# Filler matmuls on the tensor engine during four waits: index scoring, key norms, sparse-attention logits and the output projection

A Trainium2 kernel in raw Bass, reviewed for correctness before it was run.

## The reference

~~~python
import math
import jax, jax.numpy as jnp
from jax import lax
import numpy as np
D_MODEL = 1024
BATCH = 1
SEQ = 512
DEPTH = 2
DEC_BATCH = 1
DEC_SEQ = 32
PAST_LEN = 256
CHUNK = 64
HEAD_DIM = 64
N_HEADS_A = 8
N_HEADS_B = 8
WIDTH_A = N_HEADS_A * HEAD_DIM
WIDTH_B = N_HEADS_B * HEAD_DIM
MIX_WIDTH = WIDTH_A + WIDTH_B
IDX_HEADS = 8
IDX_DIM = 64
TOPK_MAX = 256
Q_BLOCK = 128
N_BUCKETS = 32
T5_MAX_DISTANCE = 128
D_FF = 2816
CONV_WIDTH = 3
EPS = 1e-6
PROJ_SPLITS = (WIDTH_A, WIDTH_A, WIDTH_A, WIDTH_B, WIDTH_B, WIDTH_B, IDX_HEADS * IDX_DIM, IDX_DIM, IDX_HEADS)
PROJ_WIDTH = 3 * WIDTH_A + 3 * WIDTH_B + IDX_HEADS * IDX_DIM + IDX_DIM + IDX_HEADS
kernel_name = "hybrid_stickbreaking_dsa_convffn_step"
def rms_norm(x, g):
    xf = x.astype(jnp.float32)
    y = xf * lax.rsqrt(jnp.mean(xf * xf, axis=-1, keepdims=True) + EPS)
    return (y * g.astype(jnp.float32)).astype(x.dtype)
def split_cols(a, sizes):
    out, start = [], 0
    for s in sizes:
        out.append(a[..., start:start + s])
        start += s
    return out
def to_blocks(a, bs):
    B, T = a.shape[:2]
    return a.reshape((B, T // bs, bs) + a.shape[2:]).swapaxes(0, 1)
def from_blocks(a):
    a = a.swapaxes(0, 1)
    return a.reshape((a.shape[0], a.shape[1] * a.shape[2]) + a.shape[3:])
def t5_bucket(rel):
    half = N_BUCKETS // 2
    max_exact = half // 2
    base = jnp.where(rel > 0, half, 0)
    n = jnp.abs(rel)
    large = max_exact + (jnp.log(jnp.maximum(n, 1).astype(jnp.float32) / max_exact)
                         / math.log(T5_MAX_DISTANCE / max_exact) * (half - max_exact)).astype(jnp.int32)
    large = jnp.minimum(large, half - 1)
    return base + jnp.where(n < max_exact, n, large)
def stick_breaking(q, k, v, q_pos, k_pos):
    B, T, H, dh = q.shape
    bs = min(Q_BLOCK, T)
    scale = dh ** -0.5
    def block(args):
        qb, pb = args
        z = jnp.einsum('bqhd,bkhd->bhqk', qb, k).astype(jnp.float32) * scale
        causal = (k_pos[None, :] < pb[:, None])[None, None]
        log_beta = jax.nn.log_sigmoid(z)
        log_1mb = jnp.where(causal, jax.nn.log_sigmoid(-z), 0.0)
        between = lax.cumsum(log_1mb, axis=3, reverse=True) - log_1mb
        w = jnp.where(causal, jnp.exp(log_beta + between), 0.0)
        return jnp.einsum('bhqk,bkhd->bqhd', w.astype(v.dtype), v)
    out = lax.map(block, (to_blocks(q, bs), q_pos.reshape(T // bs, bs)))
    return from_blocks(out)
def indexed_sparse_attention(q, k, v, qi, ki, wi, q_pos, k_pos, rel_bias, top_k):
    B, T, H, dh = q.shape
    L = k.shape[1]
    bs = min(Q_BLOCK, T)
    kf = k.reshape(B, L, H * dh)
    vf = v.reshape(B, L, H * dh)
    gather = jax.vmap(lambda a, i: a[i])
    def block(args):
        qb, qib, wib, pb = args
        s = jax.nn.relu(jnp.einsum('bqhd,bkd->bqhk', qib, ki).astype(jnp.float32) * IDX_DIM ** -0.5)
        score = jnp.einsum('bqhk,bqh->bqk', s, wib.astype(jnp.float32) * IDX_HEADS ** -0.5)
        admissible = (k_pos[None, :] // CHUNK) <= (pb[:, None] // CHUNK)
        score = jnp.where(admissible[None], score, -jnp.inf)
        _, idx = lax.top_k(score, top_k)
        sel_pos = k_pos[idx]
        valid = (sel_pos // CHUNK) <= (pb[None, :, None] // CHUNK)
        ks = gather(kf, idx).reshape(B, bs, top_k, H, dh)
        vs = gather(vf, idx).reshape(B, bs, top_k, H, dh)
        logits = jnp.einsum('bqhd,bqkhd->bqhk', qb, ks).astype(jnp.float32) * dh ** -0.5
        bias = rel_bias[t5_bucket(sel_pos - pb[None, :, None])].astype(jnp.float32)
        logits = logits + jnp.swapaxes(bias, 2, 3)
        logits = jnp.where(valid[:, :, None, :], logits, -jnp.inf)
        p = jax.nn.softmax(logits, axis=-1)
        return jnp.einsum('bqhk,bqkhd->bqhd', p.astype(vs.dtype), vs)
    out = lax.map(block, (to_blocks(q, bs), to_blocks(qi, bs), to_blocks(wi, bs), q_pos.reshape(T // bs, bs)))
    return from_blocks(out)
def conv_ffn(h, conv_state, w_up, conv_w, conv_b, w_down):
    T = h.shape[1]
    u = h @ w_up
    ext = jnp.concatenate([conv_state, u], axis=1)
    c = conv_b
    for i in range(CONV_WIDTH):
        c = c + ext[:, i:i + T] * conv_w[i]
    a, g = jnp.split(c, 2, axis=-1)
    y = (jax.nn.silu(g) * a) @ w_down
    return y, ext[:, ext.shape[1] - (CONV_WIDTH - 1):]
def trunk_layer(x, q_pos, caches, top_k, rel_bias, norm1, w_in, q_norm, k_norm, w_out, norm2, w_up, conv_w, conv_b, w_down):
    B, T, _ = x.shape
    h = rms_norm(x, norm1)
    a_q, a_k, a_v, b_q, b_k, b_v, i_q, i_k, i_w = split_cols(h @ w_in, PROJ_SPLITS)
    a_q = a_q.reshape(B, T, N_HEADS_A, HEAD_DIM)
    a_k = a_k.reshape(B, T, N_HEADS_A, HEAD_DIM)
    a_v = a_v.reshape(B, T, N_HEADS_A, HEAD_DIM)
    b_q = rms_norm(b_q.reshape(B, T, N_HEADS_B, HEAD_DIM), q_norm)
    b_k = rms_norm(b_k.reshape(B, T, N_HEADS_B, HEAD_DIM), k_norm)
    b_v = b_v.reshape(B, T, N_HEADS_B, HEAD_DIM)
    i_q = i_q.reshape(B, T, IDX_HEADS, IDX_DIM)
    new_rows = (a_k, a_v, b_k, b_v, i_k)
    if caches is None:
        ka, va, kb, vb, ki = new_rows
        conv_state = jnp.zeros((B, CONV_WIDTH - 1, 2 * D_FF), x.dtype)
    else:
        ka, va, kb, vb, ki = [jnp.concatenate([c, r], axis=1) for c, r in zip(caches[:5], new_rows)]
        conv_state = caches[5]
    k_pos = jnp.arange(ka.shape[1], dtype=jnp.int32)
    o_a = stick_breaking(a_q, ka, va, q_pos, k_pos)
    o_b = indexed_sparse_attention(b_q, kb, vb, i_q, ki, i_w, q_pos, k_pos, rel_bias, top_k)
    x = x + jnp.concatenate([o_a.reshape(B, T, WIDTH_A), o_b.reshape(B, T, WIDTH_B)], axis=-1) @ w_out
    f, conv_new = conv_ffn(rms_norm(x, norm2), conv_state, w_up, conv_w, conv_b, w_down)
    return x + f, new_rows + (conv_new,)
def setup_inputs(seed: int = 0) -> dict:
    key = jax.random.key(seed)
    ks = jax.random.split(key, 20)
    f32 = jnp.float32
    nrm = lambda k, shape, s=1.0: jax.random.normal(k, shape, f32) * s
    return {
        "x_prompt": nrm(ks[0], (BATCH, SEQ, D_MODEL)),
        "x_sample": nrm(ks[1], (DEC_BATCH, DEC_SEQ, D_MODEL)),
        "cache_a_k": nrm(ks[2], (DEPTH, DEC_BATCH, PAST_LEN, N_HEADS_A, HEAD_DIM)),
        "cache_a_v": nrm(ks[3], (DEPTH, DEC_BATCH, PAST_LEN, N_HEADS_A, HEAD_DIM)),
        "cache_b_k": nrm(ks[4], (DEPTH, DEC_BATCH, PAST_LEN, N_HEADS_B, HEAD_DIM)),
        "cache_b_v": nrm(ks[5], (DEPTH, DEC_BATCH, PAST_LEN, N_HEADS_B, HEAD_DIM)),
        "cache_idx_k": nrm(ks[6], (DEPTH, DEC_BATCH, PAST_LEN, IDX_DIM)),
        "state_ffn_conv": nrm(ks[7], (DEPTH, DEC_BATCH, CONV_WIDTH - 1, 2 * D_FF)),
        "rel_bias": nrm(ks[8], (N_BUCKETS, N_HEADS_B), 0.5),
        "norm1": 1.0 + nrm(ks[9], (DEPTH, D_MODEL), 0.01),
        "w_in": nrm(ks[10], (DEPTH, D_MODEL, PROJ_WIDTH), D_MODEL ** -0.5),
        "q_norm": 1.0 + nrm(ks[11], (DEPTH, HEAD_DIM), 0.01),
        "k_norm": 1.0 + nrm(ks[12], (DEPTH, HEAD_DIM), 0.01),
        "w_out": nrm(ks[13], (DEPTH, MIX_WIDTH, D_MODEL), MIX_WIDTH ** -0.5),
        "norm2": 1.0 + nrm(ks[14], (DEPTH, D_MODEL), 0.01),
        "w_up": nrm(ks[15], (DEPTH, D_MODEL, 2 * D_FF), D_MODEL ** -0.5),
        "conv_w": nrm(ks[16], (DEPTH, CONV_WIDTH, 2 * D_FF), CONV_WIDTH ** -0.5),
        "conv_b": nrm(ks[17], (DEPTH, 2 * D_FF), 0.01),
        "w_down": nrm(ks[18], (DEPTH, D_FF, D_MODEL), D_FF ** -0.5),
    }
def reference(x_prompt, x_sample, cache_a_k, cache_a_v, cache_b_k, cache_b_v, cache_idx_k, state_ffn_conv,
              rel_bias, norm1, w_in, q_norm, k_norm, w_out, norm2, w_up, conv_w, conv_b, w_down):
    t_p = x_prompt.shape[1]
    t_s = x_sample.shape[1]
    past = cache_a_k.shape[2]
    pos_p = jnp.arange(t_p, dtype=jnp.int32)
    pos_s = past + jnp.arange(t_s, dtype=jnp.int32)
    topk_p = min(TOPK_MAX, t_p // 4)
    topk_s = min(TOPK_MAX, (past + t_s) // 4)
    yp, ys = x_prompt, x_sample
    p_states, s_states = [], []
    for l in range(DEPTH):
        lw = (rel_bias, norm1[l], w_in[l], q_norm[l], k_norm[l], w_out[l], norm2[l], w_up[l], conv_w[l], conv_b[l], w_down[l])
        yp, st_p = trunk_layer(yp, pos_p, None, topk_p, *lw)
        caches = (cache_a_k[l], cache_a_v[l], cache_b_k[l], cache_b_v[l], cache_idx_k[l], state_ffn_conv[l])
        ys, st_s = trunk_layer(ys, pos_s, caches, topk_s, *lw)
        p_states.append(st_p)
        s_states.append(st_s)
    stk = lambda sts, i: jnp.stack([s[i] for s in sts], axis=0)
    p_a_k, p_a_v, p_b_k, p_b_v, p_idx_k, p_conv = [stk(p_states, i) for i in range(6)]
    s_a_k, s_a_v, s_b_k, s_b_v, s_idx_k, s_conv = [stk(s_states, i) for i in range(6)]
    return (yp, ys, p_a_k, p_a_v, p_b_k, p_b_v, p_idx_k, p_conv, s_a_k, s_a_v, s_b_k, s_b_v, s_idx_k, s_conv)
_drawn_inputs = setup_inputs
def setup_inputs(seed=0):
    import zlib
    import numpy as np
    out = dict(_drawn_inputs(seed))
    spreads = {}
    factors = {'q_norm': 8.0, 'k_norm': 6.074, 'norm2': 3.924, 'conv_b': 4.445}
    for name, (base, spread) in spreads.items():
        noise = np.random.default_rng([zlib.crc32(name.encode()), seed]).standard_normal(out[name].shape)
        drawn = base * np.exp(spread * noise) if base else spread * noise
        out[name] = __import__('jax').numpy.asarray(drawn.astype(out[name].dtype))
    for name, factor in factors.items():
        out[name] = (out[name] * factor).astype(out[name].dtype)
    return out
~~~

## The kernel before

This version passed the check below.

Parts that the change does not touch are left out, as marked.

~~~python
from contextlib import ExitStack
import math
import numpy as np
import concourse.bass as bass
from concourse import mybir
F32 = mybir.dt.float32
F32R = mybir.dt.float32r
BF16 = mybir.dt.bfloat16
ALU = mybir.AluOpType
ACT = mybir.ActivationFunctionType
P = 128
DM, SEQ, DEPTH, DEC, PAST = 1024, 512, 2, 32, 256
CHUNK, HD, NH, IDX_HEADS = 64, 64, 8, 8
DFF = 2816
EPS = 1e-6
N_BUCKETS, T5_MAX = 32, 128
TOK = SEQ + DEC
HALF = TOK // 2
KT = DM // P
PAIRS = NH // 2
QB = SEQ // P
KS = PAST + DEC
SKB = 3
TOPK_P = min(256, SEQ // 4)
TOPK_S = min(256, (PAST + DEC) // 4)
FT = DFF // P
PARTS = [8, 8, FT - 16]
UFT = 2 * FT
BIG = float(2.0 ** 100)
OUTSIDE = -3.0e38
TAKEN = -3.35e38
TAKEN_MAX = -3.2e38
EARLY = 3
AHEAD = KT - 2
X_CHUNKS = 4
LINE = 640
REL0 = 511
ZCAP = 40.0
COLS = [SEQ - c * P for c in range(QB)]
WOFF = [sum((b + 1) * P for b in range(c)) for c in range(QB + 1)]
# ... lines 41 to 76 left out
B_TILES = [(2 * p + e, b) for p in range(PAIRS) for b in range(QB) for e in range(2)] + [("s", 0), ("s", 1)]
# ... lines 78 to 237 left out
def trunk(nc, io, out):
    units, steps = schedule()
    NU = len(units)
    unit_no = {u: n for n, u in enumerate(units)}
    RAW, SPLIT = 2, 2
# ... lines 243 to 265 left out
    with ctx:
        def sb(name, shape, dt=F32):
            return ctx.enter_context(nc.sbuf_tensor(name, shape, dt))
        def sem(name):
            return ctx.enter_context(nc.semaphore(name))
# ... lines 271 to 273 left out
        with ExitStack() as early:
            def eb(name, shape, dt=F32):
                return early.enter_context(nc.sbuf_tensor(name, shape, dt))
# ... lines 277 to 279 left out
        with ExitStack() as pro:
            x_nat = pro.enter_context(nc.sbuf_tensor("x_nat", [P, QB, DM], F32))
            xs_nat = pro.enter_context(nc.sbuf_tensor("xs_nat", [DEC, DM], F32))
# ... lines 283 to 306 left out
        with ExitStack() as same:
            work = same.enter_context(nc.sbuf_tensor("work", [P, WOFF[QB]], F32))
# ... lines 309 to 330 left out
        U = TOK + 4
# ... lines 332 to 336 left out
        g_ps = [ctx.enter_context(nc.psum_tensor(f"g_ps{i}", [P, 2, 512], F32)) for i in range(2)]
        a_pair = [ctx.enter_context(nc.psum_tensor(f"a_ps{i}", [P, 2, 512], F32)) for i in range(2)]
        a_ps = [a_pair[i // 2][:, i % 2, :] for i in range(4)]
        slots = g_ps + a_pair
        def gslot(l, key):
            return slots[slot_of[(l, key)]]
        line_dram = nc.dram_tensor("bias_line", (NH, LINE), F32, kind="Internal").ap()
        turns_dram = nc.dram_tensor("bias_turns", (NH, P, LINE), F32, kind="Internal").ap()
# ... lines 345 to 375 left out
        IB = QB + 1
# ... lines 377 to 431 left out
        def gview(l, key, parts=P):
            return gslot(l, key)[0:parts, :, 0:HALF]
        def halves(ap):
            return ap.rearrange("p (a b) -> p a b", a=2)
        def unit_shape(n):
            kind, i = units[n]
            if kind == "ik":
                return KT, HD + IDX_HEADS
            if kind == "wd":
                return PARTS[i // KT], P
            return KT, P
        def unit_source(l, n):
            kind, i = units[n]
            if kind in ("wo",):
                src = io["w_out"][l][:, i * P:(i + 1) * P]
            elif kind == "ua":
# ... lines 448 to 454 left out
            else:
                W = NH * HD
                at = {"aq": 0, "ak": W, "av": 2 * W, "bq": 3 * W, "bk": 4 * W, "bv": 5 * W, "iq": 6 * W, "ik": 7 * W}[kind]
                w = HD + IDX_HEADS if kind == "ik" else P
                src = io["w_in"][l][:, at + i * P:at + i * P + w]
            return src.rearrange("(k p) c -> p k c", p=P)
        q_use = [("iq", p) for p in range(PAIRS)] + [("aq", p) for p in range(PAIRS)] + [("bq", p) for p in range(PAIRS)]
        k_use = [("ik", 0)] + [("ak", p) for p in range(PAIRS)] + [("bk", p) for p in range(PAIRS)]
        def q_slot(kind, p):
            return q_use.index((kind, p)) % 2
# ... lines 465 to 468 left out
        def rows_source(kind, p):
            if kind in ("av", "bv"):
                return (nraw, vb)[p % 2][:]
            return k_t[:, k_slot(kind, p), :]
        def z_view(c):
            bank, off = [(0, 0), (1, 0), (2, 0), (1, COLS[1])][c]
            return a_ps[bank][:, off:off + COLS[c]]
        def w_view(t, c):
            off = [0, 512, 1024, 512 + COLS[1]][c]
            return t[:, off:off + COLS[c]]
        ZB = [(0, 512), (512, 512), (1024, 256)]
        SPLIT_W = [512, COLS[1], 256]
# ... lines 481 to 493 left out
        def pair_weights(w, e, c):
            if w == "b":
                return w_view((wts, work)[e], c)
            bank, off = [(0, 0), (1, 0), (2, 0), (1, COLS[1])][c]
            return a_wts(e, bank)[:, off:off + COLS[c]]
        def prob_f(j):
            return prob[:].rearrange("p a b -> p (a b)")[:, 0:TOK] if j % 2 == 0 else nraw[:]
# ... lines 501 to 520 left out
        def x_low(pool, j):
            pool.tensor_tensor(h_lo[:, j, :], prob_f(j), h_hi[:, j, :].bitcast(F32), ALU.subtract).then_inc(x_split.sem, 1)
        def freed(eng, l, key):
            eng.sem_inc(g_free[slot_of[(l, key)]].sem, 1)
        row_keys = [k for l, k in rows_out.nth if l == 0]
        def prev_rows(eng, l, kind, p):
            i = row_keys.index((kind, p) if kind != "ik" else ("ik",))
            if i:
                eng.wait_ge(rows_out.sem, rows_out.at(l, row_keys[i - 1]))
            else:
                if l:
                    eng.wait_ge(tail_out.sem, tail_out.last(l, "t"))
        def idx_blocks(half):
            return (range(1, 3), range(3, IB))[half]
        def idx_shape(b):
            return (b * P, (b + 1) * P, P) if b < QB else (SEQ, KS, DEC)
        def b_width(t):
            return KS if t[0] == "s" else (t[1] + 1) * P
        o_keys = [k for l, k in o_full.nth if l == 0]
        def o_high(j):
            return act_lo[:, (j + KT // 2) % KT, :]
        def f_place(f):
            part = 0
            while f >= PARTS[part]:
                f -= PARTS[part]
                part += 1
            return part, f
        def v_product(pe, l, w, p):
            if w == "b" or p == 0:
                pe.wait_ge(t_done.sem, t_done.at(l, ("T", w + "v", p if w == "b" else PAIRS - 1)))
            key = o_keys[o_keys.index((w, p)) - 1]
            if o_keys.index((w, p)):
                pe.wait_ge(o_out.sem, o_out.at(l, key))
            for c in range(QB):
                for e in range(2):
                    d = slice(e * HD, (e + 1) * HD)
                    mm = pe.matmul(a_ps[3][d, c * P:SEQ], v_nat[:, c, p * P + e * HD:p * P + (e + 1) * HD], pair_weights(w, e, c),
                                   start=(c == 0), stop=(c == QB - 1), skip_group_check=True)
            mm.then_inc(o_full.sem, 1)
        def sample_values(pe, w, at):
            for p in range(PAIRS):
                for kb in range(SKB):
                    r = P if kb < 2 else DEC
                    for e in range(2):
                        o = at(p, kb) + e * DEC
                        mm = pe.matmul(a_ps[3][e * HD:(e + 1) * HD, p * DEC:(p + 1) * DEC], vs_nat[w][0:r, kb, p * P + e * HD:p * P + (e + 1) * HD],
                                       wts[0:r, o:o + DEC], start=(kb == 0), stop=(kb == SKB - 1), skip_group_check=True)
            return mm
        def user_done(eng, l, kind, p):
            def w(e, key):
                eng.wait_ge(e.sem, e.at(l, key))
            if kind == "iq":
                w(i_full, (p, QB, 1))
            elif kind in ("aq", "ak"):
                w(az_full, 2 * p + 1)
                if kind == "ak":
                    w(g_full, ("T", kind, p))
            elif kind in ("bq", "bk"):
                w(bl_full, (2 * p + 1, QB - 1))
                if kind == "bk":
                    w(g_full, ("T", kind, p))
            else:
# ... lines 583 to 591 left out
        def topk_rounds(dve, l):
            prompt = [(P, score_of(b), excl[:, WOFF[b]:WOFF[b + 1]]) for b in range(1, QB)]
            sample = [(DEC, score_of(QB), excl_s[:])]
            if l:
# ... lines 596 to 599 left out
            for jobs, top in ((prompt, TOPK_P), (sample, TOPK_S)):
                for turn in range(top // 8):
# ... lines 602 to 607 left out
                    if turn < top // 8 - 1:
                        yield True
                for n, s, ex in jobs:
                    dve.tensor_scalar(ex, s, TAKEN_MAX, -BIG, ALU.is_gt, ALU.mult)
                dve.drain()
                dve.sem_inc(tk_done.sem, 1)
                yield True
        def o_evac(dve, l, w, h):
            dve.wait_ge(o_full.sem, o_full.at(l, (w, h)))
# ... lines 617 to 628 left out
        def _(sp):
# ... lines 630 to 640 left out
            for l, st in steps:
# ... lines 642 to 677 left out
                elif k == "LG":
                    sp.wait_ge(xg_done.sem, xg_done.at(l, ("X", 1, KT - 1)))
                    if l:
                        sp.wait_ge(r_done.sem, r_done.last(l, ("bk", PAIRS - 1)))
                    sp.dma_start(gains[:], io["gains"][l]).then_inc(gains_in.sem, 16)
                    sp.dma_start(qk_gain[:], io["qk_gain"][l]).then_inc(gains_in.sem, 16)
                elif k == "LK":
# ... lines 685 to 706 left out
                    sp.dma_start(vs_nat[w][:, 0:2, :], src).then_inc(vcache_in[w].sem, 16)
                elif k == "E" and st[1] == "ik":
                    sp.wait_ge(e_done.sem, e_done.at(l, st))
                    sp.dma_start(ik_t[HD:P, :], ik_t[0:HD, :]).then_inc(ikdup.sem, 16)
# ... lines 711 to 745 left out
        def _(act):
# ... lines 747 to 752 left out
            for l, st in steps:
# ... lines 754 to 762 left out
                elif k == "X":
# ... lines 764 to 772 left out
                    else:
                        act.wait_ge(gains_in.sem, gains_in.at(l, "g"))
                        act.wait_ge(x_new.sem, x_new.at(l, ("wo", j)))
                        act.wait_ge(g_full.sem, g_full.at(l, ("G", "bk", PAIRS - 1)))
                    if i >= 2:
                        act.wait_ge(x_split.sem, x_split.at(*x_order[i - 2]))
# ... lines 779 to 787 left out
                elif k == "Y":
                    act.wait_ge(v_done.sem, v_done.at(l, st[1:]))
                    if st[1:] == ("bq", 0):
                        act.wait_ge(g_full.sem, g_full.at(l, ("T", "bv", 1)))
                    act.activation(vb[:], va[:], ACT.Ln)
                    act.drain()
# ... lines 794 to 909 left out
                elif k == "QS":
                    pair = st[1]
                    act.wait_ge(r_done.sem, r_done.at(l, ("bq", pair)))
                    act.wait_ge(o_full.sem, o_full.at(l, ("a", "s")))
                    for e in range(2):
                        r = slice(e * HD, (e + 1) * HD)
                        act.activation(q_smp[r, pair, e, :], q_t[r, q_slot("bq", pair), SEQ:TOK], ACT.Copy)
                elif k == "E" and st[1] in ("ua", "ug"):
                    kind, f = st[1], st[2]
# ... lines 919 to 929 left out
                elif k == "F":
# ... lines 931 to 940 left out
                    if j == 0:
                        if part:
                            act.wait_ge(g_full.sem, g_full.at(l, ("G", "wd", part * KT - 1)))
                        else:
                            act.wait_ge(g_full.sem, g_full.at(l, ("G", "wo", KT - 1)))
                    for lo, src in ((0, cbuf["ua"][:, 0:SEQ]), (SEQ, cbuf["ua"][:, SEQ + 2:U - 2])):
                        ins = act.activation(act_hi[:, j, lo:lo + (SEQ if lo == 0 else DEC)], src, ACT.Copy)
                    ins.then_inc(a_hi.sem, 1)
                elif k == "tail":
                    act.wait_ge(g_full.sem, g_full.at(l, st))
                    act.wait_ge(rows_out.sem, rows_out.at(l, row_keys[-1]))
                    g = gslot(l, st)
                    ins = act.activation(tail_nat[:], g[0:UFT, 0, :].rearrange("p (a c) -> p a c", a=4), ACT.Copy)
                    act.drain()
                    freed(act, l, st)
                    act.sem_inc(tail_nat_done.sem, 1)
                elif k == "YT":
                    m = st[1]
                    cols = slice(m * P, (m + 1) * P)
                    g = gslot(l, st)
                    act.wait_ge(g_full.sem, g_full.at(l, st))
                    act.activation(y_rows[:, :, cols], g[:, 0, :].rearrange("p (t c) -> p t c", t=QB), ACT.Copy)
# ... lines 963 to 967 left out
        def _(pe):
            pe.wait_ge(pro_in, 112)
            for i in range(2):
                mm = pe.matmul(g_ps[0][0:NH, i, 0:LINE // 2], wts[0:N_BUCKETS, 0:NH], work[0:N_BUCKETS, i * LINE // 2:(i + 1) * LINE // 2], start=True, stop=True)
            mm.then_inc(pro_full, 1)
            for j in range(KT):
# ... lines 974 to 979 left out
                    pe.transpose(g[:, 0, t * P:(t + 1) * P], x_nat[:, t, j * P:(j + 1) * P], ident)
                pe.transpose(g[:, 1, 0:DEC], xs_nat[:, j * P:(j + 1) * P], ident[0:DEC, 0:DEC]).then_inc(pro_full, 1)
            for l, st in steps:
                k = st[0]
                if st[:3] in used:
                    g = gslot(l, st[:3])
                    if not (k == "G" and st[3] == 1):
                        slot = slot_of[(l, st[:3])]
                        mine = slot_uses[slot]
                        turn = mine.index((l, st[:3]))
                        first = wide_first[(l, slot)] == st[:3]
                        if slot == 2 and first:
                            pe.wait_ge(v_done.sem, v_done.at(l, ("R", 2)))
                        elif slot == 3 and first:
                            pe.wait_ge(o_out.sem, o_out.at(l, ("b", "s")))
                            pe.wait_ge(bt_out.sem, bt_out.at(l, ("s", 1)))
                        elif slot == 3 and turn == 0:
                            pe.wait_ge(pro_free, KT)
                        elif turn:
                            pe.wait_ge(g_free[slot].sem, g_free[slot].at(*mine[turn - 1]))
                if k == "G":
                    n = unit_no[(st[1], st[2])]
                    kind, i = units[n]
                    kt, c = unit_shape(n)
                    s = (l * NU + n) % SPLIT
                    if st[3] == 0:
                        pe.wait_ge(lo_done, l * NU + n + 1)
                    for j in range(st[3] * kt // 2, (st[3] + 1) * kt // 2):
                        xh, xl = h_hi[:, j, :], h_lo[:, j, :]
                        if kind == "ik":
                            pe.wait_ge(x_split.sem, x_split.at(l, ("X", 1, j)))
                        if (kind, i) == ("ua", 0):
                            pe.wait_ge(x_split.sem, x_split.at(l, ("X", 2, j)))
                        if kind == "wd":
                            xh, xl = act_hi[:, j, :], act_lo[:, j, :]
                            if i % KT == 0:
                                pe.wait_ge(a_lo.sem, a_lo.at(l, sum(PARTS[:i // KT]) + j))
                        if kind == "wo":
                            xh, xl = o_high(j), act_hi[:, j, :]
                            if i < 2:
                                pe.wait_ge(o_split.sem, o_split.at(l, j))
                        for a in range(2):
                            mov = slice(a * HALF, (a + 1) * HALF)
                            pe.matmul(g[0:c, a, 0:HALF], w_hi[:, s, j, 0:c], xh[:, mov], start=(j == 0), stop=False)
                            pe.matmul(g[0:c, a, 0:HALF], w_hi[:, s, j, 0:c], xl[:, mov], start=False, stop=False)
                        for a in range(2):
                            mov = slice(a * HALF, (a + 1) * HALF)
                            mm = pe.matmul(g[0:c, a, 0:HALF], w_lo[:, s, j, 0:c], xh[:, mov], start=False, stop=(j == kt - 1))
                    if st[3] == 1:
                        mm.then_inc(g_full.sem, 1)
                elif k == "par":
                    pe.wait_ge(par_in.sem, par_in.at(l, "p"))
                    for i in range(6):
                        mm = pe.transpose(g[:, 0, i * UFT:(i + 1) * UFT], par_nat[:, i, :], ident[0:UFT, 0:UFT])
                    mm.then_inc(g_full.sem, 1)
                elif k == "kc":
                    pe.wait_ge(cache_in[st[1]].sem, cache_in[st[1]].at(l, "k"))
                    for p in range(PAIRS):
                        for t in range(2):
                            mm = pe.transpose(g[:, p // 2, (p % 2) * 256 + t * P:(p % 2) * 256 + (t + 1) * P], cache[:, t, p * P:(p + 1) * P], ident)
                    mm.then_inc(g_full.sem, 1)
                elif k == "kci":
                    pe.wait_ge(cache_in["i"].sem, cache_in["i"].at(l, "k"))
                    for t in range(2):
                        mm = pe.transpose(g[:, 0, t * P:(t + 1) * P], cache[:, t, 0:P], ident)
                    mm.then_inc(g_full.sem, 1)
                elif k == "R":
                    if st[1] == 1:
                        if l:
                            pe.wait_ge(g_free[2].sem, g_free[2].last(l, slot_last[(2, l - 1)]))
                        pe.wait_ge(sqx_done.sem, sqx_done.at(l, st))
                    else:
                        pe.wait_ge(b_max.sem, b_max.at(l, btiles[-1]))
                        pe.wait_ge(sqx_done.sem, sqx_done.at(l, st))
                    for a in range(2):
                        mm = pe.matmul(a_ps[a][:, 0:HALF], ones, sq[:, 1, a * HALF:(a + 1) * HALF], start=True, stop=True)
                    mm.then_inc(r_full.sem, 1)
                elif k == "N":
                    st = ("S", *st[1:])
                    pe.wait_ge(sq_done.sem, sq_done.at(l, st))
                    for a in range(2):
                        mm = pe.matmul(g[:, a, 0:HALF], head_ones, sq_slot(st)[:, a * HALF:(a + 1) * HALF], start=True, stop=True)
                    mm.then_inc(g_full.sem, 1)
                elif k == "T":
                    kind, p = st[1], st[2]
                    if kind == "bk":
                        pe.wait_ge(r_done.sem, r_done.at(l, ("bk", p)))
                    else:
                        pe.wait_ge(e_done.sem, e_done.at(l, ("E", kind, p)))
                    c = HD + IDX_HEADS if kind == "ik" else P
                    src = rows_source(kind, p)[0:c]
                    for t in range(QB):
                        pe.transpose(g[:, 0, t * P:t * P + c], src[:, t * P:(t + 1) * P], ident[0:c, 0:c])
                    pe.transpose(g[0:DEC, 1, 0:c], src[:, SEQ:TOK], ident[0:c, 0:c]).then_inc(g_full.sem, 1)
                elif k == "tail":
                    pe.wait_ge(a_hi.sem, a_hi.at(l, FT - 1))
                    for j in range(4):
                        mm = pe.transpose(g[0:UFT, 0, j * P:(j + 1) * P], tails[:, j, :], ident)
                    mm.then_inc(g_full.sem, 1)
                elif k == "IDX":
                    p = st[1]
                    pe.wait_ge(e_done.sem, e_done.at(l, ("E", "iq", p)))
                    if st[1:] == (0, 0):
                        pe.wait_ge(ikdup.sem, ikdup.at(l, "i"))
                        pe.wait_ge(kc_done.sem, kc_done.at(l, "i"))
                        if l:
                            pe.wait_ge(o_out.sem, o_out.last(l, ("b", "s")))
                        pe.wait_ge(v_done.sem, v_done.at(l, ("R", 1)))
                        if l:
                            pe.wait_ge(g_free[3].sem, g_free[3].last(l, slot_last[(3, l - 1)]))
                        else:
                            pe.wait_ge(g_free[3].sem, g_free[3].at(l, ("G", "iq", 1)))
                    for b in idx_blocks(st[2]):
                        q0, w, nq = idx_shape(b)
                        for e in range(2):
                            i = itiles.index((p, b, e))
                            r = slice(e * HD, (e + 1) * HD)
                            if i >= 4:
                                pe.wait_ge(i_relu.sem, i_relu.at(l, itiles[i - 4 + (1 - e)]))
                            keys = ik_t[r, 0:w] if b < QB else iks_t[r, 0:w]
                            pe.matmul(a_ps[i % 4][0:nq, 0:w], q_t[r, q_slot("iq", p), q0:q0 + nq], keys, start=True, stop=True).then_inc(i_full.sem, 1)
                elif k == "AZ":
                    h = st[1]
                    p, e = divmod(h, 2)
                    pe.wait_ge(e_done.sem, e_done.at(l, ("E", "ak", p)))
                    if h == 0:
                        pe.wait_ge(i_relu.sem, i_relu.at(l, itiles[-1]))
                    else:
                        pe.wait_ge(a_w.sem, a_w.at(l, h - 1))
                    if e == 0:
                        pe.wait_ge(swapped[p % 2].sem, swapped[p % 2].at(l, p))
                    for c in (3, 0, 1, 2):
# ... lines 1112 to 1114 left out
                        else:
                            r = slice((1 - e) * HD, (2 - e) * HD)
                            ks, q = swap_of("ak", p)[r], swap_of("aq", p)[r]
                        pe.matmul(z_view(c), ks[:, c * P:(c + 1) * P], q[:, c * P:SEQ], start=(c != 1), stop=False, skip_group_check=True)
                    for c in range(QB):
                        z = z_view(c)
                        mm = pe.matmul(z[:, 0:P], ident_b, causal_b, start=False, stop=False, skip_group_check=True)
                    mm.then_inc(az_full.sem, 1)
                elif k == "AS":
                    h = st[1]
                    pe.wait_ge(a_sp.sem, a_sp.at(l, (h, 1)))
                    last = w_view(work, QB - 1)
                    pe.matmul(z_view(3), neg_tri, last, start=False, stop=False, skip_group_check=True)
                    for c in (2, 1, 0):
                        pe.wait_ge(s_hi.sem, s_hi.at(l, (h, c)))
                        z = z_view(c)
                        pe.matmul(z[:, (3 - c) * P:], neg_ones, last, start=False, stop=False, skip_group_check=True)
                        for d in range(c, QB - 1):
                            mask = neg_tri_r if d == c else neg_ones_r
                            pe.matmul(z[:, (d - c) * P:], mask, w_view(sp_hi, d), start=False, stop=False, skip_group_check=True)
                    for c in (2, 1, 0):
                        if c == 2:
# ... lines 1137 to 1140 left out
                        for d in range(c, QB - 1):
                            mask = neg_tri_r if d == c else neg_ones_r
                            mm = pe.matmul(z[:, (d - c) * P:], mask, w_view(sp_lo, d), start=False, stop=(c == 0 and d == QB - 2), skip_group_check=True)
                    mm.then_inc(as_full.sem, 1)
                elif k == "YT":
# ... lines 1146 to 1154 left out
                elif k in ("ASZ", "ASS", "ASV"):
                    zs = [a_ps[0][:, 0:256], a_ps[0][:, 256:512], a_ps[1][0:DEC, 0:256]]
                    if k == "ASZ":
# ... lines 1158 to 1160 left out
                        for kb in range(SKB):
                            for p in range(PAIRS):
                                w = P if kb < 2 else DEC
                                pe.matmul(zs[kb][:, p * 64:(p + 1) * 64], ks_t["a"][:, p, kb * P:kb * P + w], q_smp[:, p, :, :],
                                          start=(p == 0 and kb != 1), stop=False, skip_group_check=True)
                        for h in range(NH):
                            mm = pe.matmul(zs[2][:, h * DEC:(h + 1) * DEC], ident_b[0:DEC, 0:DEC], causal_b[0:DEC, 0:DEC], start=False, stop=False, skip_group_check=True)
                        mm.then_inc(az_full.sem, 1)
                    elif k == "ASS":
                        pe.wait_ge(a_sp.sem, a_sp.at(l, ("s", 1)))
                        sps = [work[:, 0:256], work[:, 256:512], work[0:DEC, 512:768]]
                        pe.matmul(zs[0], neg_tri, sps[0], start=False, stop=False, skip_group_check=True)
                        pe.matmul(zs[0], neg_ones, sps[1], start=False, stop=False, skip_group_check=True)
                        pe.matmul(zs[0], neg_ones[0:DEC, :], sps[2], start=False, stop=False, skip_group_check=True)
                        pe.matmul(zs[1], neg_tri, sps[1], start=False, stop=False, skip_group_check=True)
                        pe.matmul(zs[1], neg_ones[0:DEC, :], sps[2], start=False, stop=True, skip_group_check=True)
                        pe.matmul(zs[2], neg_tri[0:DEC, 0:DEC], sps[2], start=False, stop=True, skip_group_check=True).then_inc(as_full.sem, 1)
                    else:
                        pe.wait_ge(a_w.sem, a_w.at(l, "s"))
                        pe.wait_ge(o_out.sem, o_out.at(l, ("a", PAIRS - 1)))
                        mm = sample_values(pe, "a", lambda p, kb: (kb * 256 if kb < 2 else 512) + p * 64)
                        mm.then_inc(o_full.sem, 1)
                elif k == "BL":
                    j = st[1]
                    pair = btiles[2 * j:2 * j + 2]
                    b = pair[0][1]
                    w = b_width(pair[0])
                    if j == 0:
                        pe.wait_ge(a_w.sem, a_w.at(l, "s"))
                    else:
                        pe.wait_ge(b_max.sem, b_max.at(l, btiles[2 * j - 1]))
                    if (0, 1) in pair:
                        pe.wait_ge(tk_done.sem, tk_done.at(l, "p"))
                    if pair[0][0] == "s":
                        pe.wait_ge(kc_done.sem, kc_done.at(l, "b"))
                        pe.wait_ge(tk_done.sem, tk_done.at(l, "s"))
                        for half in range(2):
                            z = a_ps[half][:, 0:w]
                            for r in range(2):
                                p = 2 * half + r
                                pe.matmul(z[r * 64:(r + 1) * 64, :], q_smp[:, p, :, :], ks_t["b"][:, p, :], start=True, stop=False, skip_group_check=True)
                            pe.matmul(z, rep_b[0:DEC, :], excl_s[:], start=False, stop=True, skip_group_check=True).then_inc(bl_full.sem, 1)
                    else:
                        p = pair[0][0] // 2
                        if b == 0:
                            pe.wait_ge(r_done.sem, r_done.at(l, ("bk", p)))
                        for e in range(2):
                            r = slice(e * HD, (e + 1) * HD)
                            pe.matmul(a_ps[e][:, 0:w], q_t[r, q_slot("bq", p), b * P:(b + 1) * P], k_t[r, k_slot("bk", p), 0:w], start=True, stop=False)
                        for e in range(2):
                            pe.matmul(a_ps[e][:, 0:w], ident_b, excl[:, WOFF[b]:WOFF[b] + w], start=False, stop=True).then_inc(bl_full.sem, 1)
                elif k == "BT":
                    i = st[1]
                    if i % 2 == 0 and i:
                        pe.wait_ge(bt_out.sem, bt_out.at(l, btiles[i - 1]))
                    if i % 2 and btiles[i][1] == 2:
                        p = btiles[i][0] // 2
                        pe.wait_ge(o_out.sem, o_out.at(l, ("b", p - 1) if p else ("a", "s")))
# ... lines 1219 to 1238 left out
        def _(dve):
# ... lines 1240 to 1243 left out
            dve.memset(one_c[:], 1.0)
            dve.memset(excl[:, 0:P], 0.0)
            dve.drain()
            dve.memset(excl[0:CHUNK, CHUNK:P], -BIG)
            dve.drain()
            dve.sem_inc(pro_set, 1)
            topk = [topk_rounds(dve, l) for l in range(DEPTH)]
            for l, st in steps:
                k = st[0]
                if k == "par":
                    dve.wait_ge(g_full.sem, g_full.at(l, st))
                    dve.wait_ge(gains_in.sem, gains_in.at(l, "g"))
                    dve.tensor_copy(par[:].rearrange("p a f -> p (a f)"), gslot(l, st)[:, 0, 0:6 * UFT])
                    dve.tensor_scalar(qk_gain[:, 0:1], qk_gain[:, 0:1], HD ** -0.5, None, ALU.mult)
                    dve.drain()
                    freed(dve, l, st)
                elif k == "kc":
                    dve.wait_ge(g_full.sem, g_full.at(l, st))
                    if l:
                        dve.wait_ge(o_full.sem, o_full.last(l, (st[1], "s")))
                    g = gslot(l, st)
                    for a in range(2):
                        dve.tensor_copy(ks_t[st[1]][:, 2 * a:2 * a + 2, 0:PAST], g[:, a, :].rearrange("p (b k) -> p b k", b=2))
# ... lines 1267 to 1269 left out
                elif k == "kci":
                    dve.wait_ge(g_full.sem, g_full.at(l, st))
                    if l:
                        dve.wait_ge(i_full.sem, i_full.last(l, itiles[-1]))
                    dve.tensor_copy(iks_t[:, 0:PAST], gslot(l, st)[:, 0, 0:PAST])
                    dve.drain()
                    dve.sem_inc(kc_done.sem, 1)
                    freed(dve, l, st)
                elif k in ("N", "R"):
# ... lines 1279 to 1281 left out
                    else:
                        dve.wait_ge(r_full.sem, r_full.at(l, st))
                        for a in range(2):
                            dve.tensor_scalar(va[:, a * HALF:(a + 1) * HALF], a_ps[a][:, 0:HALF], 1.0 / DM, EPS, ALU.mult, ALU.add)
                    dve.drain()
                    dve.sem_inc(v_done.sem, 1)
                    if k == "N":
                        freed(dve, l, st)
                elif k == "X":
                    if st == ("X", 2, 0):
                        dve.wait_ge(g_full.sem, g_full.at(l, ("N", "bk", PAIRS - 1)))
                    if st[1] == 1 and l == 0:
                        j = st[2]
# ... lines 1295 to 1318 left out
                elif k == "W":
# ... lines 1320 to 1324 left out
                    else:
                        k_free(dve, l, "bk", p)
                        dve.scalar_tensor_tensor(k_t[:, k_slot("bk", p), :], norm_raw("bk"), qk_gain[:, 1:2], vb[:], ALU.mult, ALU.mult)
                        dve.drain()
                        dve.tensor_copy(ks_t["b"][:, p, PAST:KS], k_t[:, k_slot("bk", p), SEQ:TOK])
                    dve.drain()
                    dve.sem_inc(r_done.sem, 1)
                elif k == "E":
# ... lines 1333 to 1335 left out
                    if kind in ("iq", "aq"):
                        q_free(dve, l, kind, p)
                        dve.scalar_tensor_tensor(halves(q_t[:, q_slot(kind, p), :]), g, HD ** -0.5, halves(rstd[:]), ALU.mult, ALU.mult)
                        if kind == "aq":
# ... lines 1340 to 1342 left out
                            for e in range(2):
                                r = slice(e * HD, (e + 1) * HD)
                                dve.scalar_tensor_tensor(q_smp[r, p, e, :], g[r, 1, HALF - DEC:HALF], HD ** -0.5, rstd[r, SEQ:TOK], ALU.mult, ALU.mult)
                    elif kind in ("ik", "av", "bv", "ak"):
                        if kind in ("ik", "ak"):
                            k_free(dve, l, kind, p)
                        elif p >= 2:
# ... lines 1350 to 1352 left out
                        else:
                            dve.wait_ge(g_full.sem, g_full.at(l, ("T", "av", PAIRS - 2 + p)))
                        c = HD + IDX_HEADS if kind == "ik" else P
                        dst = rows_source(kind, p)[0:c]
                        dve.tensor_tensor(halves(dst), gview(l, ("G", kind, p), c), halves(rstd[0:c, :]), ALU.mult)
                        if kind == "ik":
                            if l:
                                dve.wait_ge(i_full.sem, i_full.last(l, itiles[-1]))
                            dve.tensor_tensor(halves(ik_t[0:HD, :]), gview(l, ("G", kind, p), HD), halves(rstd[0:HD, :]), ALU.mult)
                            dve.tensor_tensor(iks_t[0:HD, PAST:KS], g[0:HD, 1, HALF - DEC:HALF], rstd[0:HD, SEQ:TOK], ALU.mult)
                        if kind == "ak":
                            dve.tensor_tensor(ks_t["a"][:, p, PAST:KS], g[:, 1, HALF - DEC:HALF], rstd[:, SEQ:TOK], ALU.mult)
                    elif kind in ("bq", "bk"):
                        if (kind, p) == ("bq", 0):
                            dve.wait_ge(g_full.sem, g_full.at(l, ("T", "bv", 2)))
                        else:
                            dve.wait_ge(sq_done.sem, sq_done.at(l, sq_keys[sq_keys.index(("S", kind, p)) - 1]))
# ... lines 1370 to 1409 left out
                elif k == "IDX":
                    for b in idx_blocks(st[2]):
                        for e in range(2):
# ... lines 1413 to 1417 left out
                            if h == 0 and b == 1:
                                dve.wait_ge(t_done.sem, t_done.at(l, ("T", "ik", 0)))
                                if l:
                                    dve.wait_ge(g_full.sem, g_full.last(l, ("G", "wd", 3 * KT - 1)))
# ... lines 1422 to 1520 left out
_OUT = [("y_p", (1, SEQ, DM)), ("y_s", (1, DEC, DM)),
# ... lines 1522 to 1527 left out
def kernel(**inputs):
# ... lines 1529 to 1540 left out
    for name, a in data.items():
        arrays["in_" + name] = a
        io[name] = nc.dram_tensor("in_" + name, a.shape, mybir.dt.from_np(a.dtype), kind="ExternalInput").ap()
    out = {}
    for name, shape in _OUT:
        ap = nc.dram_tensor("out_" + name, shape, F32, kind="ExternalOutput").ap()
# ... lines 1547 to 1557 left out
~~~

## The change

The tensor engine goes idle at four known waits in each layer, and its clock drops after an idle window. The change adds `idle_products`, which issues short runs of identity matmuls just before or between those waits so that the array stays warm. The products go to columns `HALF:512` of a projection bank, which the 272-column halves never use. They are issued with `start=False`, so they do not clear the written-bits of the live columns. The operands `ident_b` and `excl` are already on chip, so no new buffer or semaphore is needed.

~~~diff
--- before.py
+++ after.py
@@ -544,8 +544,11 @@
             while f >= PARTS[part]:
                 f -= PARTS[part]
                 part += 1
             return part, f
+        def idle_products(pe, bank, n):
+            for _ in range(n):
+                pe.matmul(bank[:, HALF:512], ident_b, excl[:, 0:512 - HALF], start=False, stop=False, skip_group_check=True)
         def v_product(pe, l, w, p):
             if w == "b" or p == 0:
                 pe.wait_ge(t_done.sem, t_done.at(l, ("T", w + "v", p if w == "b" else PAIRS - 1)))
             key = o_keys[o_keys.index((w, p)) - 1]
@@ -1003,8 +1006,10 @@
                     kt, c = unit_shape(n)
                     s = (l * NU + n) % SPLIT
                     if st[3] == 0:
                         pe.wait_ge(lo_done, l * NU + n + 1)
+                    elif (kind, i) == ("wo", 0):
+                        idle_products(pe, g[:, 0, :], 12)
                     for j in range(st[3] * kt // 2, (st[3] + 1) * kt // 2):
                         xh, xl = h_hi[:, j, :], h_lo[:, j, :]
                         if kind == "ik":
                             pe.wait_ge(x_split.sem, x_split.at(l, ("X", 1, j)))
@@ -1054,8 +1059,10 @@
                     for a in range(2):
                         mm = pe.matmul(a_ps[a][:, 0:HALF], ones, sq[:, 1, a * HALF:(a + 1) * HALF], start=True, stop=True)
                     mm.then_inc(r_full.sem, 1)
                 elif k == "N":
+                    if st[1:] == ("bk", 1):
+                        idle_products(pe, g[:, 0, :], 18)
                     st = ("S", *st[1:])
                     pe.wait_ge(sq_done.sem, sq_done.at(l, st))
                     for a in range(2):
                         mm = pe.matmul(g[:, a, 0:HALF], head_ones, sq_slot(st)[:, a * HALF:(a + 1) * HALF], start=True, stop=True)
@@ -1079,8 +1086,10 @@
                 elif k == "IDX":
                     p = st[1]
                     pe.wait_ge(e_done.sem, e_done.at(l, ("E", "iq", p)))
                     if st[1:] == (0, 0):
+                        if l == 0:
+                            idle_products(pe, gslot(l, ("T", "ik", 0))[:, 1, :], 12)
                         pe.wait_ge(ikdup.sem, ikdup.at(l, "i"))
                         pe.wait_ge(kc_done.sem, kc_done.at(l, "i"))
                         if l:
                             pe.wait_ge(o_out.sem, o_out.last(l, ("b", "s")))
@@ -1187,8 +1196,10 @@
                     w = b_width(pair[0])
                     if j == 0:
                         pe.wait_ge(a_w.sem, a_w.at(l, "s"))
                     else:
+                        if pair[0] == (NH - 2, 0):
+                            idle_products(pe, gslot(l, ("G", "bv", PAIRS - 1))[:, 0, :], 28)
                         pe.wait_ge(b_max.sem, b_max.at(l, btiles[2 * j - 1]))
                     if (0, 1) in pair:
                         pe.wait_ge(tk_done.sem, tk_done.at(l, "p"))
                     if pair[0][0] == "s":
~~~

## The check

The check is the build for the chip, then a run in the instruction-level simulator with its race detector on. The run must end, and the outputs must be finite and agree with the reference within bounds. The ways it can end:

A. it passes
B. a data race: two accesses to the same memory (SBUF, PSUM or DRAM) that nothing orders, a PSUM bank conflict among them
C. a semaphore race: a wait that different increments can meet, or an increment or clear that is not ordered with a wait and can change what the wait sees
D. deadlock or hang: instructions wait on each other for ever, whether the build finds the cycle, the simulator stops, or the run times out
E. NaN or inf turns up in an output or on the way
F. wrong values: finite, but they differ from the reference by more than the check allows
G. a read of memory that was never written or still holds another tile's data, or an access out of bounds
H. the build refuses the kernel: no space, an operand or instruction that the hardware rules do not allow, or a check of the builder such as low-precision accumulation
I. the chip stops the program with an error

## The review, before the run

**Moving operand (highest risk).** `HALF` is 272, so each product reads `excl[:, 0:240]`. `WOFF` is [0, 128, 384, 768, 1280]. Only columns 0:128 are constant, set by `dve.memset(excl[:, 0:P], 0.0)` and the `-BIG` corner. Columns 128:240 belong to block 1. The only visible writer of those columns is the end of `topk_rounds`, `dve.tensor_scalar(ex, s, TAKEN_MAX, -BIG, ...)`.

- **`IDX (0,0)`, `l == 0`.** Top-k ranks scores that the `IDX` matmuls produce, so it cannot have run yet. All 12 products read 112 columns per partition that no instruction has written. The simulator fills these with NaN, so PSUM columns 400:512 would receive NaN if the read went through. No consumer reads those columns before a later owner overwrites them, so the final outputs would survive. The read itself is still illegal, and a check made at the instruction stops there. Four lines at the head of the vector program are not shown. A whole-tensor memset there would make the visible memset of `[:, 0:P]` pointless, so one is unlikely.
- **`N ("bk", 1)`.** The first visible tensor-engine wait on `tk_done` is in `BL` for the pair containing `(0, 1)`. If this step precedes that one, the read of columns 128:240 is ordered against the top-k write only through whatever other waits happen to lie between. The schedule is not shown, so a race on `excl` remains possible.
- **`BL (6,0)` and `wo 0`.** Both follow the `tk_done` wait in program order, so `excl` is written. The next layer's top-k comes after later `IDX` products, so the write-after-read is ordered.

**PSUM banks.** The Trainium skill's PSUM page forbids two engines on one bank and quadrant at once, even at disjoint columns.

- `wo 0`: the slot is owned and mid-accumulation, and no reader starts before `g_full`. Safe.
- `N bk 1`: the `g_free` wait at the loop top precedes the products. Safe.
- `IDX`: the target is bank 1 of the `("T", "ik", 0)` slot, with no `g_free` wait. That bank also holds `g[0:DEC, 1, 0:c]`. If the transpose precedes `IDX`, its evacuation may read partitions 0:32 of the bank while the products write all 128.
- `BL (6,0)`: the target is bank 0 of the `("G", "bv", 3)` slot, again with no `g_free` wait. Safety depends on that slot's last reader being ordered by an earlier wait.

**Written-bits.** With `start=False`, each product overwrites where the bit is clear and adds where it is set. It never clears a live column. At `wo 0` the `j == 0` matmul has cleared the bank, so the first filler overwrites. Later owners begin with `start=True` or a transpose, so leftovers in columns 272:512 do not reach a result.

**Numerics.** With written data the sums are at most 28 times 2^100 on top of stale finite values, well inside fp32.

**Semaphores.** No increment or wait is added or moved, and `mm` is not reassigned by the helper. Every `then_inc` still sits on its original instruction. No new deadlock.

**Build.** The shapes are a 128x128 identity, a 128x240 moving operand and a 128x240 output inside one bank. The operand pair already appears in `BL`, and `skip_group_check=True` is set. `g` is bound at both sites that use it, and the `gslot` keys name real steps. `(NH - 2, 0)` occurs once per layer, in the `j != 0` branch.

**Least trust:** the layer-0 `IDX` site, which reads `excl[:, 128:240]` before any writer. The bank writes at `IDX` and `BL`, with no `g_free` wait at the site, come second. The change passes only if NaN in dead PSUM columns goes unnoticed and both slots happen to be quiet.

Chances: A 0.23, B 0.19, C 0.01, D 0.01, E 0.23, F 0.02, G 0.29, H 0.01, I 0.01.

Forecast: G.

## The result

The version read memory that it had not written, or went out of bounds.

~~~text
RuntimeError: Attempt to read data for sbuf tensor excl (id: 31) accessed memory that's partially uninitialized
~~~

## The repair

A later version passed the same check. Against the failing version:

~~~diff
--- before.py
+++ after.py
@@ -541,19 +541,19 @@
             return act_lo[:, (j + KT // 2) % KT, :]
         def f_place(f):
             part = 0
             while f >= PARTS[part]:
                 f -= PARTS[part]
                 part += 1
             return part, f
         def idle_products(pe, bank, n):
             for _ in range(n):
-                pe.matmul(bank[:, HALF:512], ident_b, excl[:, 0:512 - HALF], start=False, stop=False, skip_group_check=True)
+                pe.matmul(bank[:, HALF:512], ident_b, cb[:].rearrange("p a b -> p (a b)")[:, 0:512 - HALF], start=False, stop=False, skip_group_check=True)
         def v_product(pe, l, w, p):
             if w == "b" or p == 0:
                 pe.wait_ge(t_done.sem, t_done.at(l, ("T", w + "v", p if w == "b" else PAIRS - 1)))
             key = o_keys[o_keys.index((w, p)) - 1]
             if o_keys.index((w, p)):
                 pe.wait_ge(o_out.sem, o_out.at(l, key))
             for c in range(QB):
                 for e in range(2):
                     d = slice(e * HD, (e + 1) * HD)
@@ -1081,20 +1081,18 @@
                 elif k == "tail":
                     pe.wait_ge(a_hi.sem, a_hi.at(l, FT - 1))
                     for j in range(4):
                         mm = pe.transpose(g[0:UFT, 0, j * P:(j + 1) * P], tails[:, j, :], ident)
                     mm.then_inc(g_full.sem, 1)
                 elif k == "IDX":
                     p = st[1]
                     pe.wait_ge(e_done.sem, e_done.at(l, ("E", "iq", p)))
                     if st[1:] == (0, 0):
-                        if l == 0:
-                            idle_products(pe, gslot(l, ("T", "ik", 0))[:, 1, :], 12)
                         pe.wait_ge(ikdup.sem, ikdup.at(l, "i"))
                         pe.wait_ge(kc_done.sem, kc_done.at(l, "i"))
                         if l:
                             pe.wait_ge(o_out.sem, o_out.last(l, ("b", "s")))
                         pe.wait_ge(v_done.sem, v_done.at(l, ("R", 1)))
                         if l:
                             pe.wait_ge(g_free[3].sem, g_free[3].last(l, slot_last[(3, l - 1)]))
                         else:
                             pe.wait_ge(g_free[3].sem, g_free[3].at(l, ("G", "iq", 1)))
~~~

## Which parts matter

Each of these was run through the same check:

- only the part of the repair at lines 550 to 550 (from `pe.matmul(bank[:, HALF:512], ident_b, excl[:, 0:512 - HALF], start=Fal`) of the failing version: failed with a data race ("PsumBankConflict: PSUM bank conflict (core 0): Activation READ(g_ps1) and the earlier PE WRITE(g_ps1) both use PSUM bank 3, partitions 0-31, and nothing orders them: the earlier instruction is PE instruction #207 and engine Activation is only synchronized with PE instructions through #195. Two engines may not access one 2048-byte PSUM bank within the same 32-partition quadrant at the same time, reads included and whether or not their bytes overlap (here partitions 0-127 on PE and 0-31 on Activation): the bank is one single-ported RAM per partition and th")
- only the part of the repair at lines 1090 to 1091 (from `if l == 0:`) of the failing version: passed the check

## Why

**The fault.** `idle_products` uses `excl[:, 0:512 - HALF]` as its moving operand. With `HALF = TOK // 2 = 272`, that is columns 0:240. At the start of the kernel the vector lines shown write only columns 0:128, with `dve.memset(excl[:, 0:P], 0.0)` and the `-BIG` corner.

`WOFF` begins 0, 128, 384, so columns 128:240 lie in block 1. Their only writer shown is the end of `topk_rounds`: `dve.tensor_scalar(ex, s, TAKEN_MAX, -BIG, ALU.is_gt, ALU.mult)`. That line needs scores, and the scores come from the `IDX` matmuls.

The third call site sits at the head of `("IDX", 0, 0)` under `if l == 0:`, before the first scoring matmul of the kernel. By the code shown, each of its 12 products would therefore read 128 written columns and 112 unwritten ones. This gives the tool's words "partially uninitialized" for `excl`. The simulator stops at the read, so it does not matter that the products land in columns nobody is meant to use.

The other three sites are cleared by a run. Deleting only the `IDX` call passed, with `excl` still the operand at `N`, `BL` and `wo`. So `excl` was written by then, and no race on it was reported.

**A second fault at the same site.** Changing only the operand to `cb` removed the message about `excl` and then failed with a PSUM bank conflict. The conflict is an Activation read and an earlier PE write on bank 3 of `g_ps1`, partitions 0-31.

Each slot spans two banks. If `g_ps0` and `g_ps1` are allocated first, as the code lists them, bank 3 is the second half of `g_ps1`. Only the `IDX` site passes `[:, 1, :]`; the others pass `[:, 0, :]`. The same bank holds the sample rows of the transpose, `g[0:DEC, 1, 0:c]` with `DEC = 32`, which fits the partitions in the report. The site issues its products with no `g_free` wait in front, and the tool found nothing that orders them against the Activation read. Disjoint columns do not help.

**The repair.** Deleting `if l == 0:` and its call cures both faults: the early read of `excl` is gone, and so is the unowned write to that bank. It passes alone, so it is the part that decides.

The operand change is not needed for the check. Alone it only trades one fault for the next. In the full repair it frees the three remaining sites from depending on top-k having run.

**Not settled.**
- The Activation instruction that reads bank 3 is in lines left out. That it is the evacuation of `("T", "ik", 0)` is inferred from slot, bank and partitions.
- Which wait orders the `N` site's read of `excl` after top-k is not shown.
- What writes `cb` is not shown.

## On a chip

The unwritten read alone would probably do little: by the code shown, the products go to columns 272:512, outside the 272-column halves and the transpose's columns in that bank, though what unwritten SBUF holds on the chip is stated nowhere here. The same call's bank conflict could do real harm: the Trainium skill's PSUM page says two engines on one bank and quadrant at once raise an error and that colliding reads mostly return wrong data, even at disjoint columns. Whether the two accesses would overlap in time on a chip is not run.

## The review in hindsight

The review was right in letter and place. The deciding step was turning the slice into numbers, `excl[:, 0:240]` against `WOFF`, and then asking whether top-k could have run: "it cannot have run yet". It also judged the escape through the four hidden lines unlikely, by noting that a whole-tensor memset would make the visible one pointless.

It named the second fault at the same site too: "That bank also holds `g[0:DEC, 1, 0:c]`". The operand-only run reported a conflict that fits this.

Two doubts did not come true. It left open a race on `excl` at `N ("bk", 1)`, and it ranked the bank writes at `BL` beside those at `IDX`. The run that removed only the `IDX` call passed with both sites in place. The lines that order those sites are partly left out, so the code shown could not have closed either doubt.

The forecast was held loosely, at 0.29 with A and E at 0.23 each. The review itself said that a check made at the instruction stops at the read, which argued for more weight on G.

## What to carry to other kernels

A filler instruction whose result is thrown away still reads its operands and occupies its output bank. For each place it is issued, write out the operand's column range and find, for every column, a writer that a wait orders before it; a buffer that is full later in the kernel may be only partly written on the first trip. Then check that the issuing engine owns the whole PSUM bank at that moment, since the Trainium skill's PSUM page keeps engines apart by bank and quadrant and unused columns are no protection. After fixing the operand, check the same site again: here a second fault stood behind the first.
